# A change to a kernel

A Trainium2 kernel in raw Bass. Each change is traced through the code before it is run; then its result is given, and at the end why.

## The inputs

From the reference program:

~~~python
D_MODEL = 1024
BATCH = 1
SEQ = 2048
DEPTH = 2
CHUNK = 64
N_MIXERS = 2
N_ATTN_LAYERS = (DEPTH + 1) // 2
N_RNN_LAYERS = DEPTH // 2
ATTN_HEADS = 16
ATTN_HEAD_DIM = D_MODEL // ATTN_HEADS
ATTN_WIDTH = ATTN_HEADS * ATTN_HEAD_DIM
Q_BLOCK = 128
RNN_WIDTH = D_MODEL
RNN_BLOCK_WIDTH = 256
RNN_BLOCKS = RNN_WIDTH // RNN_BLOCK_WIDTH
CONV_WIDTH = 4
LRU_C = 8.0
DEEPNORM_ALPHA = (2.0 * DEPTH) ** 0.25
DEEPNORM_BETA = (8.0 * DEPTH) ** -0.25
LN_EPS = 1e-5
kernel_name = "fox_rglru_deepnorm_hybrid"
_drawn_inputs = setup_inputs
def setup_inputs(seed: int = 0) -> dict:
    key = jax.random.key(seed)
    ks = jax.random.split(key, 16)
    nA, nR = N_ATTN_LAYERS, N_RNN_LAYERS
    f32 = jnp.float32
    x = jax.random.normal(ks[0], (BATCH, SEQ, D_MODEL), f32)
    ln_g = 1.0 + 0.02 * jax.random.normal(ks[1], (DEPTH, D_MODEL), f32)
    ln_b = 0.02 * jax.random.normal(ks[2], (DEPTH, D_MODEL), f32)
    attn_w_in = jax.random.normal(ks[3], (nA, D_MODEL, 4 * ATTN_WIDTH + ATTN_HEADS), f32) * D_MODEL ** -0.5
    attn_b_f = jax.random.uniform(ks[4], (nA, ATTN_HEADS), f32, 1.0, 4.0)
    attn_w_out = jax.random.normal(ks[5], (nA, ATTN_WIDTH, D_MODEL), f32) * (ATTN_WIDTH ** -0.5 * DEEPNORM_BETA)
    rnn_w_in = jax.random.normal(ks[6], (nR, D_MODEL, 2 * RNN_WIDTH), f32) * D_MODEL ** -0.5
    rnn_conv_w = jax.random.normal(ks[7], (nR, CONV_WIDTH, RNN_WIDTH), f32) * CONV_WIDTH ** -0.5
    rnn_conv_b = 0.02 * jax.random.normal(ks[8], (nR, RNN_WIDTH), f32)
    rnn_w_a = jax.random.normal(ks[9], (nR, RNN_BLOCKS, RNN_BLOCK_WIDTH, RNN_BLOCK_WIDTH), f32) * RNN_BLOCK_WIDTH ** -0.5
    rnn_b_a = 0.02 * jax.random.normal(ks[10], (nR, RNN_WIDTH), f32)
    rnn_w_i = jax.random.normal(ks[11], (nR, RNN_BLOCKS, RNN_BLOCK_WIDTH, RNN_BLOCK_WIDTH), f32) * RNN_BLOCK_WIDTH ** -0.5
    rnn_b_i = 0.02 * jax.random.normal(ks[12], (nR, RNN_WIDTH), f32)
    a0 = jax.random.uniform(ks[13], (nR, RNN_WIDTH), f32, 0.9, 0.999)
    rnn_lambda = jnp.log(a0) - jnp.log1p(-a0)
    rnn_w_out = jax.random.normal(ks[14], (nR, RNN_WIDTH, D_MODEL), f32) * (RNN_WIDTH ** -0.5 * DEEPNORM_BETA)
    return {
        "x": x, "ln_g": ln_g, "ln_b": ln_b,
        "attn_w_in": attn_w_in, "attn_b_f": attn_b_f, "attn_w_out": attn_w_out,
        "rnn_w_in": rnn_w_in, "rnn_conv_w": rnn_conv_w, "rnn_conv_b": rnn_conv_b,
        "rnn_w_a": rnn_w_a, "rnn_b_a": rnn_b_a, "rnn_w_i": rnn_w_i, "rnn_b_i": rnn_b_i,
        "rnn_lambda": rnn_lambda, "rnn_w_out": rnn_w_out,
    }
def setup_inputs(seed=0):
    import zlib
    import numpy as np
    out = dict(_drawn_inputs(seed))
    spreads = {}
    factors = {'rnn_conv_b': 5.87, 'rnn_b_a': 64.0, 'rnn_b_i': 55.859}
    for name, (base, spread) in spreads.items():
        noise = np.random.default_rng([zlib.crc32(name.encode()), seed]).standard_normal(out[name].shape)
        drawn = base * np.exp(spread * noise) if base else spread * noise
        out[name] = __import__('jax').numpy.asarray(drawn.astype(out[name].dtype))
    for name, factor in factors.items():
        out[name] = (out[name] * factor).astype(out[name].dtype)
    return out
~~~

## The kernel

This version passes the check below. Parts that the changes do not touch are left out, as marked.

~~~python
import itertools
from contextlib import ExitStack
import concourse.bass as bass
from concourse import mybir
P = 128
BANK = 512
ALU = mybir.AluOpType
ACT = mybir.ActivationFunctionType
F32 = mybir.dt.float32
F32R = mybir.dt.float32r
BF16 = mybir.dt.bfloat16
AX_X = mybir.AxisListType.X
# ... lines 13 to 32 left out
def project(nc, stage, x, w, groups, gate_bias=None, cum=None):
# ... lines 34 to 38 left out
    S, D = x.shape
    KC = D // P
    ST = S // P
# ... lines 42 to 44 left out
    RING = 4
# ... lines 46 to 67 left out
    with ExitStack() as ctx:
# ... lines 69 to 117 left out
        def sync(sp, behind):
# ... lines 119 to 132 left out
            def store(t):
# ... lines 134 to 143 left out
                elif kind == "rows":
# ... lines 145 to 192 left out
        def tensor(pe):
            pe.wait_ge(ident_ready, 2)
            def turn(t):
                pe.wait_ge(*slot_sem(t))
                for b in range(2):
                    k = (2 * t + b) % 4
                    wait(pe, high_out, 2 * t + b - 3)
                    wait(pe, low_out, 2 * t + b - 3)
                    for c in range(4):
                        mm = nc.tensor.transpose(tps[k][:, c, :], slot(t)[:, (4 * b + c) * P:(4 * b + c + 1) * P],
                                                 ident[:, :])
                    mm.then_inc(x_turned, 1)
# ... lines 205 to 256 left out
            for t in range(4):
                turn(t)
            for c in range(NS):
                for b in range(4):
                    if b == 3 and c + 1 < NS:
                        turn(4 * c + 7)
# ... lines 263 to 266 left out
                    if b < 3 and c + 1 < NS:
                        turn(4 * c + 4 + b)
# ... lines 269 to 417 left out
        HELD["project"] = {
# ... lines 419 to 425 left out
            "summed": lambda e: (e.wait_ge(f_dve, 6 * NS + 1), e.wait_ge(f_scan, NS)),
# ... lines 427 to 432 left out
def attend(nc, stage, qs, ks, vs, gs, cum, ys):
    pa, ident = HELD.pop("project"), HELD["ident"]
    pa_sync, pa_gpsimd, pa_tensor, pa_scalar, pa_vector = pa["programs"]
    S = qs.shape[2]
# ... lines 437 to 440 left out
    STEPS = 2 * QT
# ... lines 442 to 460 left out
    with ExitStack() as ctx:
# ... lines 462 to 530 left out
        summed = a.sem("summed")
# ... lines 532 to 620 left out
        def gpsimd(pool):
            pa_gpsimd(pool)
            pa["summed"](pool)
# ... lines 624 to 635 left out
            def add_halves(n):
                pool.wait_ge(moved, 2 * n + 2)
                nc.gpsimd.tensor_tensor(att[:, n % AR, :], att[:, n % AR, :], low_sum[:, n % 2, :], ALU.add)\
                    .then_inc(summed, 1)
            def finish(n):
# ... lines 641 to 647 left out
                wait(pool, summed, n + 1)
# ... lines 649 to 657 left out
        def tensor(pe):
            pa_tensor(pe)
            def score(it, s, j):
# ... lines 661 to 664 left out
                elif i == 0 and j == 0:
# ... lines 666 to 675 left out
            def turn(it, s, j):
                if j == 0:
                    wait(pe, probs_ready, it * STEPS + s + 1)
                c = first[s] + j
                wait(pe, low_out, it * CH + c - TB + 1)
                if it == 0 and c == 0:
                    pa["out"](pe)
                for k in range(width(s, j) // P):
                    t0 = (j * PB + k) * P
                    mm = nc.tensor.transpose(tps[c % TB][:, k, :], probs[s % ROWS][:, t0:t0 + P], ident[:, :])
                mm.then_inc(turned, 1)
            def weigh(it, g, lo, hi):
                hp, gh, b = g // GT, g % GT, g % 2
                KT = 2 * gh + 2
                if lo == 0:
# ... lines 691 to 693 left out
                    elif gh == 0:
# ... lines 695 to 710 left out
            def step(it, s, begun):
# ... lines 712 to 723 left out
                for j in range(parts):
                    if order and order[j][0]:
                        turn(t_it, t_s, order[j][1])
                    elif order:
# ... lines 728 to 741 left out
        def scalar(act, beside):
# ... lines 743 to 761 left out
            def move(it, g):
# ... lines 763 to 771 left out
                wait(act, summed, n - 1)
# ... lines 773 to 775 left out
            def step(it, s, begun):
                def at(d, run):
# ... lines 778 to 780 left out
                    elif n < 0 and begun:
# ... lines 782 to 795 left out
        def vector(dve, beside):
# ... lines 797 to 833 left out
            def finish(n):
# ... lines 835 to 841 left out
                dve.wait_ge(summed, n + 1)
# ... lines 843 to 847 left out
            def step(it, s, begun):
                def at(d, run):
# ... lines 850 to 852 left out
                    elif n < 0 and begun:
# ... lines 854 to 890 left out
def recur(nc, stage, us, gs, conv_w, conv_b, w_a, b_a, w_i, b_i, lam, w_out, x1, ln_g, ln_b, out):
# ... lines 892 to 896 left out
    S, D = x1.shape
    ys1 = nc.dram_tensor("y_gated", (2, D, S), F32, kind="Internal").ap()
    KC, ST = D // P, S // P
    NC = S // BANK
    BLOCKS = w_a.shape[0]
    CT = 2
    STEPS = BLOCKS * NC
    STRIPS = 4 * BLOCKS
    TILES = STRIPS * NC
    RING = 4
# ... lines 907 to 924 left out
    turns_after = {4: (0,), 5: (1, 2), 6: (3,), 7: (4,), 8: (5,), 9: (6,), 10: (7,)}
# ... lines 926 to 935 left out
        return strip // 4 * 2 + strip % 2
    def is_gate(strip):
        return strip % 4 >= 2
    def tile_of(strip, c):
        if strip < 2:
            return 2 * c + strip
        return LATE + 2 * c + strip % 2 if strip >= STRIPS - 2 else NC * strip + c
    def chunk_done(c):
        return LATE + 2 * c + 2
    def step_tiles(n):
        if n < STEPS - 4:
            t = NC * (n + 2)
            return (range(t, t + NC), ()) if n < STEPS - 5 else ((t, t + 1), (t + 2, t + 3))
        t = LATE + 2 * (n - STEPS + 4)
        return (t, t + 1), ()
    def load_of(strip):
        return strip + (strip + 1) // 4 - (strip == STRIPS - 1)
    def gate_load_of(j):
        return 5 * j + 3 + (j == BLOCKS - 1)
    with ExitStack() as ctx:
        a = Alloc(nc, ctx, stage)
        xh = a.sb("xh", [P, NC, KC, BANK], F32R)
        with ExitStack() as overlay:
            xl_raw = Alloc(nc, overlay, stage).sb("xl_raw", [P, NC, KC, BANK])
        xl = a.sb("xl", [P, NC, KC, BANK], F32R)
        wst = a.sb("wst", [P, KC, P])
        with ExitStack() as overlay:
            o = Alloc(nc, overlay, stage)
            wh = o.sb("wh", [P, 2, KC, P], F32R)
            wl = o.sb("wl", [P, 2, KC, P], F32R)
        xt1 = a.sb("xt1", [P, RING, D])
        with ExitStack() as overlay:
            o = Alloc(nc, overlay, stage)
            gwh = o.sb("gwh", [P, 2, CT, CT * P], F32R)
            gwl = o.sb("gwl", [P, 2, CT, CT * P], F32R)
        gain = a.sb("gain", [P, D])
        shift = a.sb("shift", [P, D])
        work = a.sb("work", [P, 4, D])
        with ExitStack() as overlay:
            o = Alloc(nc, overlay, stage)
            ya = o.sb("ya", [P, 2, KC, YW], F32R)
            yb = o.sb("yb", [P, 2, KC, YW], F32R)
        with ExitStack() as overlay:
            again = Alloc(nc, overlay, stage).sb("again", [P, RING, D])
        u = a.sb("u", [P, CT, HALO + BANK])
        uc = [a.sb(f"uc{i}", [P, CT, BANK]) for i in range(2)]
        gate = a.sb("gate", [P, CT, BANK])
        uh = a.sb("uh", [P, CT, BANK], F32R)
        ul = a.sb("ul", [P, CT, BANK], F32R)
        stg = a.sb("stg", [P, RING, BANK])
        carry = a.sb("carry", [P, CT])
        rows = a.sb("rows", [NPAR * KT, P])
        par = a.sb("par", [P, NPAR, KT])
        decay = a.sb("decay", [P, KT])
        ndecay = a.sb("ndecay", [P, KT])
        tiny = a.sb("tiny", [P, 8, KT])
        stats = a.sb("stats", [P, 2, DH, 6])
        mean_var = a.sb("mean_var", [P, 2, 2])
        rstd = a.sb("rstd", [P, 2, 2])
        banks = [a.ps(f"banks{i}", [P, 2, BANK]) for i in range(4)]
        r_, i_, a_, q_ = (work[:, k, :].rearrange("p (t s) -> p t s", t=CT) for k in range(4))
        yl, yh = a_.bitcast(F32R), q_.bitcast(F32R)
        def psum(t):
            return banks[t % RING // 2][:, t % 2, :]
        def gps(k, t):
            return banks[2 + k][:, t, :]
# ... lines 1002 to 1007 stand in the diff
        def m_weights(r, l, c, h):
            return chunk((xh, xl)[l], 2 * (1 - r) + c // 4)[:, 2 * (c % 4) + h, :]
        def m_block(r, t, c):
            return chunk(t, 2 * (1 - r) + c // 4)[:, 2 * (c % 4):2 * (c % 4) + 2, :]
        def whole(t, k):
            return chunk(t, k).rearrange("p c s -> p (c s)").rearrange("p (l c s) -> p l c s", l=2, c=KC)
        def m_rows(r, j):
            if r == 0 and j >= 4:
                return (ya, yb)[j % 2][:, :, :, :]
            return whole((xh, xl)[j % 2], 2 * r + j % 4 // 2)
        def residual(r, n):
            return (work, xt1)[r][:, n % RING, :]
        y_first = [a.sem(f"y_first{i}") for i in range(WP)]
        y_loaded = [a.sem(f"y_loaded{i}") for i in range(4)]
        r_loaded = [a.sem(f"r_loaded{i}") for i in range(RING)]
        m_stored = [a.sem(f"m_stored{i}") for i in range(RING)]
        m_loaded = [a.sem(f"m_loaded{i}") for i in range(WP)]
        p_loaded, m_high, m_split, m_products, summed, stat, rooted_rows, inverted, normed, gained, shifted = (
            a.sem(n) for n in ("p_loaded", "m_high", "m_split", "m_products", "summed", "stat", "rooted_rows", "inverted",
                               "normed", "gained", "shifted"))
        last_shifted = a.sem("last_shifted")
        loaded_again = a.sem("loaded_again")
        w_loaded = a.sem("w_loaded")
        rows_loaded = a.sem("rows_loaded")
        u_loaded = a.sem("u_loaded")
        g_loaded = a.sem("g_loaded")
        stored = [a.sem(f"stored{i}") for i in range(RING)]
        y_stored = a.sem("y_stored")
        clear = a.sem("clear")
        par_turned = a.sem("par_turned")
        par_ready = a.sem("par_ready")
        par_act = a.sem("par_act")
        par_own = a.sem("par_own")
        decay_ready = a.sem("decay_ready")
        x_turned = a.sem("x_turned")
        high_out = a.sem("high_out")
        low_out = a.sem("low_out")
        w_high = a.sem("w_high")
        w_split = a.sem("w_split")
        products = a.sem("products")
        evac = a.sem("evac")
        tapped = a.sem("tapped")
        convolved = a.sem("convolved")
        u_split = a.sem("u_split")
        gates = a.sem("gates")
        sig = a.sem("sig")
        decayed = a.sem("decayed")
        squared = a.sem("squared")
        inputs = a.sem("inputs")
        rest = a.sem("rest")
        rooted = a.sem("rooted")
        fed = a.sem("fed")
        scanned = a.sem("scanned")
        carried = a.sem("carried")
        gated = a.sem("gated")
        y_split = a.sem("y_split")
        block = ctx.enter_context(nc.Block())
        def stored_through(engine, t):
            for s in range(RING):
                wait(engine, stored[s], 16 * ((t - s) // RING + 1) if t >= s else 0)
        def features(n):
            return slice(n // NC * CT, n // NC * CT + CT)
        def positions(n, back=0):
            return slice(n % NC * BANK - back, (n % NC + 1) * BANK)
        def column(v, n, t):
            k = n // NC * CT + t
            return v[:, k:k + 1]
        @block.sync
        def _(sp):
# ... lines 1077 to 1086 left out
            def load_residual(r, n):
                sp.dma_start(residual(r, n), m_x[r][n * P:(n + 1) * P, :]).then_inc(r_loaded[n % RING], 16)
            def load_gain(r):
                for v, row in zip((gain, shift), m_ln[r]):
                    sp.dma_start(v[:, :], row.partition_broadcast(P)).then_inc(p_loaded, 16)
            def store_rows(r, n):
                sp.wait_ge(shifted, ST * r + n + 1)
                sp.dma_start(m_out[r][n * P:(n + 1) * P, :], residual(r, n)).then_inc(m_stored[n % RING], 16)
            def load_weights(half):
                sp.wait_ge(products, chunk_done(half))
                for c in range(4 * half, 4 * half + 4):
                    sp.dma_start(m_block(1, xl_raw, c), m_w[1][:, c, :].rearrange("p (h d) -> p h d", h=DH))\
                        .then_inc(m_loaded[c // CP], 16)
            def load_strip(strip):
                col = (D if is_gate(strip) else 0) + row_tile(strip) * P
                wait(sp, w_split, load_of(strip))
                sp.dma_start(wst[:, :, :], w_v[:, :, col:col + P]).then_inc(w_loaded, 16)
            def load_gate_weights(j):
                wait(sp, w_split, gate_load_of(j))
                raws = wst[:, :, :].rearrange("p c f -> p (c f)").rearrange("p (g c d) -> p g c d", g=2, c=CT)
                for g, w in enumerate((w_a, w_i)):
                    sp.dma_start(raws[:, g, :, :], w[j].rearrange("(c p) d -> p c d", p=P)).then_inc(w_loaded, 16)
            def store_tile(t):
                strip, c = place(t)
                dst = gs if is_gate(strip) else us
                f = row_tile(strip) * P
                sp.wait_ge(evac, t + 1)
                sp.dma_start(dst[f:f + P, c * BANK:(c + 1) * BANK], stg[:, t % RING, :]).then_inc(stored[t % RING], 16)
            def load_u(n):
                wait(sp, convolved, n * HALO * CT)
                if n == 0:
                    sp.wait_ge(x_turned, 2 * (KEPT + RING))
                stored_through(sp, tile_of(n // NC * 4 + 1, n % NC))
                if n % NC == 0:
                    sp.dma_start(u[:, :, HALO:], u_v[:, features(n), positions(n)]).then_inc(u_loaded, 16)
                else:
                    sp.dma_start(u[:, :, :], u_v[:, features(n), positions(n, HALO)]).then_inc(u_loaded, 16)
            def load_gate(n):
                wait(sp, y_split, 2 * n)
                stored_through(sp, tile_of(n // NC * 4 + 3, n % NC))
                sp.dma_start(gate[:, :, :], g_v[:, features(n), positions(n)]).then_inc(g_loaded, 16)
            def store_y(n):
                for k, y in enumerate((yh, yl)):
                    sp.wait_ge(y_split, 2 * n + 1 + k)
                    sp.dma_start(y_v[k, :, features(n), positions(n)], raw(y)).then_inc(y_stored, 16)
            def load_first_weights(c):
                sp.dma_start(m_block(0, xl_raw, c), m_w[0][:, c, :].rearrange("p (h d) -> p h d", h=DH))\
                    .then_inc(m_loaded[c // CP], 16)
            def load_first_y(c):
                for j in range(2):
                    sp.dma_start(raw(m_rows(0, j)[:, :, c, :]), m_y[0][:, :, c, j * YW:(j + 1) * YW])\
                        .then_inc(y_first[c // CP], 16)
            def behind(n):
                if n == GROUPS - 15:
                    at["scored"](sp)
                    for c in range(2):
                        load_first_weights(c)
                if n == GROUPS - 12:
                    at["weighed"](sp, GROUPS - at["half"])
                    for c in range(2, 4):
                        load_first_weights(c)
                if n == GROUPS - 8:
                    at["last_scored"](sp)
                    at["stored"](sp, GROUPS - 17)
                    for c in range(4):
                        load_first_y(c)
                if n == GROUPS - 5:
                    at["weighed"](sp, GROUPS)
                    at["turned"](sp)
                    for c in range(4, KC):
# ... lines 1157 to 1167 stand in the diff
            r0 = 0
            for v in (conv_w, conv_b, b_a, b_i, lam):
                src = v.rearrange("k (t p) -> (k t) p", p=P)
                sp.dma_start(rows[r0:r0 + src.shape[0], :], src).then_inc(rows_loaded, 16)
                r0 += src.shape[0]
            load_strip(0)
            for j in range(4, 6):
                load_y(0, j)
            for n in range(ST - RING):
                store_rows(0, n)
                if n < KEPT:
                    sp.wait_ge(x_turned, 2 * n + 2)
                sp.wait_ge(m_stored[n % RING], 16 * (n // RING + 1))
                load_residual(0, n + RING)
                if n == 5:
                    load_strip(1)
                if n in (6, 8):
                    load_y(0, n // 2 + 3)
            sp.wait_ge(m_products, ST - 2)
            for n in range(KEPT, KEPT + RING):
                sp.dma_start(again[:, n % RING, :], x1[n * P:(n + 1) * P, :]).then_inc(loaded_again, 16)
            for n in range(ST - RING, ST):
                store_rows(0, n)
            for t in range(EARLY):
                store_tile(t)
                if t == 3:
                    load_strip(2)
            load_u(0)
            load_gate_weights(0)
            load_strip(3)
            for n in range(STEPS):
                before, behind = step_tiles(n)
                tiles = (*before, *behind)
                new_block = (n + 1) % NC == 0
                if n + 1 < STEPS and not new_block:
                    load_u(n + 1)
                if n == STEPS - 2:
                    load_y(1, 0)
                for k, t in enumerate(tiles):
                    store_tile(t)
                    if k == 0:
                        if n + 1 < STEPS and new_block:
                            load_u(n + 1)
                        if n:
                            load_gate(n - 1)
                        if n + 4 < STRIPS and not new_block:
                            load_strip(n + 4)
                        if n + 4 < STRIPS and new_block:
                            if n + 5 < STRIPS:
                                load_gate_weights((n + 1) // NC)
                            else:
                                load_strip(n + 4)
                    if n and k == min(2, len(tiles) - 1):
                        if n == STEPS - 2:
                            load_y(1, 1)
                        if n == STEPS - 1:
                            for m in range(RING):
                                load_residual(1, m)
                        store_y(n - 1)
                        if n == STEPS - 4 or n == STEPS - 3:
                            load_weights(n - STEPS + 4)
                if n + 4 < STRIPS and new_block:
                    if n + 5 < STRIPS:
                        load_strip(n + 4)
                    else:
                        load_gate_weights((n + 1) // NC)
            load_gate(STEPS - 1)
            for j in range(2, 4):
                load_y(1, j)
            sp.wait_ge(gates, STEPS)
            load_gain(1)
            for n in range(ST - 1):
                store_rows(1, n)
                if n + RING < ST:
                    sp.wait_ge(m_stored[n % RING], 16 * (ST // RING + n // RING + 1))
                    load_residual(1, n + RING)
                if n == 0:
                    store_y(STEPS - 1)
                if n in (1, 3, 4, 5):
                    load_y(1, {1: 4, 3: 5, 4: 6, 5: 7}[n])
            for h in range(DH):
                cols = slice(h * BANK, (h + 1) * BANK)
                sp.wait_ge(last_shifted, h + 1)
                sp.dma_start(m_out[1][(ST - 1) * P:ST * P, cols], residual(1, ST - 1)[:, cols])\
                    .then_inc(m_stored[(ST - 1) % RING], 16)
            for s in range(RING):
                sp.wait_ge(m_stored[s], 16 * (2 * (ST // RING) + (1 if s == (ST - 1) % RING else 0)))
        @block.gpsimd
        def _(pool):
            def scale_rows(r, n):
                m = ST * r + n
                pool.wait_ge(normed, m + 1)
                nc.gpsimd.tensor_tensor(residual(r, n), residual(r, n), gain[:, :], ALU.mult).then_inc(gained, 1)
                pool.wait_ge(gained, m + 1)
                nc.gpsimd.tensor_tensor(residual(r, n), residual(r, n), shift[:, :], ALU.add).then_inc(shifted, 1)
            at_gpsimd(pool)
            pool.wait_ge(p_loaded, 32)
            for n in range(ST):
                scale_rows(0, n)
            pool.wait_ge(x_turned, 2 * (KEPT + RING))
            for j in range(BLOCKS):
                wait(pool, convolved, j * NC * HALO * CT)
                nc.gpsimd.memset(u[:, :, 0:HALO], 0.0).then_inc(clear, 1)
            pool.wait_ge(p_loaded, 64)
            for n in range(ST - 1):
                scale_rows(1, n)
        @block.tensor
        def _(pe):
            def part(r, n, c, halves=range(DH)):
                for h in halves:
                    for k, (l, w) in enumerate(((0, 0), (0, 1), (1, 0))):
                        mm = nc.tensor.matmul(m_psum(r, n)[:, h, :], m_rows(r, n // 2)[:, l, c, n % 2 * P:(n % 2 + 1) * P],
                                              m_weights(r, w, c, h), start=(c == 0 and k == 0),
                                              stop=(c == KC - 1 and k == 2))
                return mm
            def merge_tile(r, n):
                j = n // 2
                pe.wait_ge(y_loaded[j % 4], 16 * (j // 4 + (1 if r or j % 4 >= 2 else 0) + (r * (1 if j % 4 < 2 else 2))))
                if r == 0:
# ... lines 1287 to 1294 stand in the diff
                            mm = part(r, n, c, (h,))
                        mm.then_inc(m_products, 1)
                    return
                for c in range(KC):
                    if r and n == 0:
                        pe.wait_ge(m_split, KC + c + 1)
                    mm = part(r, n, c)
                mm.then_inc(m_products, 1)
            def turn(t):
                if KEPT <= t < KEPT + RING:
                    pe.wait_ge(loaded_again, 16 * RING)
                    src = again[:, t % RING, :]
                else:
                    pe.wait_ge(shifted, t + 1)
                    src = residual(0, t)
                for b in range(2):
                    k = (2 * t + b) % 4
                    wait(pe, high_out, 2 * t + b - 3)
                    wait(pe, low_out, 2 * t + b - 3)
                    for c in range(4):
                        mm = nc.tensor.transpose(tps(k)[:, c, :], src[:, (4 * b + c) * P:(4 * b + c + 1) * P], ident[:, :])
                    mm.then_inc(x_turned, 1)
            def project_tile(t):
                strip, c = place(t)
                pe.wait_ge(w_split, load_of(strip) + 1)
                wait(pe, evac, t - RING + 1)
                if t < RING:
                    pe.wait_ge(summed, ST - 1 + t // 2)
                if t < EARLY:
                    pe.wait_ge(high_out, 8 * c + 8)
                    pe.wait_ge(low_out, 8 * c + 8)
                b = strip % 2
                for k in range(KC):
                    for m, (wt, xt) in enumerate(((wh, xh), (wh, xl), (wl, xh))):
                        mm = nc.tensor.matmul(psum(t), wt[:, b, k, :], chunk(xt, c)[:, k, :],
                                              start=(k == 0 and m == 0), stop=(k == KC - 1 and m == 2))
                mm.then_inc(products, 1)
            def gate_products(n):
                pe.wait_ge(w_split, gate_load_of(n // NC) + 1)
                pe.wait_ge(u_split, 2 * n + 2)
                wait(pe, sig, 2 * CT * n)
                for k in range(2):
                    for t in range(CT):
                        for c in range(CT):
                            for m, (wt, ut) in enumerate(((gwh, uh), (gwh, ul), (gwl, uh))):
                                mm = nc.tensor.matmul(gps(k, t), wt[:, k, c, t * P:(t + 1) * P], ut[:, c, :],
                                                      start=(c == 0 and m == 0), stop=(c == CT - 1 and m == 2))
                mm.then_inc(gates, 1)
            at_tensor(pe)
            for c in range(KC):
                pe.wait_ge(m_split, c + 1)
                pe.wait_ge(y_first[c // CP], 32 * CP)
                for n in range(RING):
                    if c == 0 and n == 0:
                        at["scores_out"](pe)
                        at["low_out"](pe)
                    if c == 0 and n == RING - 1:
                        at["moved"](pe)
                    mm = part(0, n, c)
                    if c == KC - 1:
# ... lines 1355 to 1369 stand in the diff
                    turn(k)
            for n in range(STEPS):
                before, behind = step_tiles(n)
                for t in before:
                    project_tile(t)
                if n == STEPS - 1:
                    merge_tile(1, 0)
                gate_products(n)
                for t in behind:
                    project_tile(t)
            for n in range(1, ST):
                merge_tile(1, n)
        TAP, CB, BA, BI, LAM = 0, CONV_WIDTH, CONV_WIDTH + 1, CONV_WIDTH + 2, CONV_WIDTH + 3
        T_ABS, T_EXP, T_ONE, T_LN, T_DIFF, T_SAME, T_REC, T_SP = range(8)
        @block.scalar
        def _(act):
            def weights_high(r, c):
                act.wait_ge(m_loaded[c // CP], 16 * CP * (r + 1))
                nc.scalar.activation(m_block(r, xh, c), m_block(r, xl_raw, c), ACT.Copy).then_inc(m_high, 1)
            def deviation(r, n):
                act.wait_ge(stat, (ST * r + n + 1) * (DH + 2))
                nc.scalar.activation(rstd[:, n % 2, 0:1], mean_var[:, n % 2, 1:2], ACT.Sqrt).then_inc(rooted_rows, 1)
            def high(t):
                for b in range(2):
                    act.wait_ge(x_turned, 2 * t + b + 1)
                    nc.scalar.activation(chunk(xh, t // 4)[:, 4 * b:4 * b + 4, t % 4 * P:(t % 4 + 1) * P],
                                         tps((2 * t + b) % 4), ACT.Copy).then_inc(high_out, 1)
            def evacuate(t):
                strip, _ = place(t)
                wait(act, stored[t % RING], 16 * (t // RING))
                act.wait_ge(products, t + 1)
                nc.scalar.activation(stg[:, t % RING, :], psum(t), ACT.Silu if is_gate(strip) else ACT.Copy)\
                    .then_inc(evac, 1)
            def tap(n):
                act.wait_ge(u_loaded, 16 * (n + 1))
                wait(act, inputs, n - 1)
                wait(act, u_split, 2 * n - 2)
                for t in range(CT):
                    nc.scalar.activation(uc[n % 2][:, t, :], u[:, t, HALO:], ACT.Identity, bias=column(par[:, CB, :], n, t),
                                         scale=column(par[:, CONV_WIDTH - 1, :], n, t)).then_inc(tapped, 1)
            def nonlinear(n):
                act.wait_ge(gates, n + 1)
                if n == 0:
                    act.wait_ge(decay_ready, 2)
                    act.wait_ge(x_turned, 2 * ST)
                    for s in range(RING):
                        act.wait_ge(m_stored[s], 16 * (ST // RING))
                wait(act, gated, n)
                for k, (v, bias) in enumerate(((r_, BA), (i_, BI))):
                    for t in range(CT):
                        nc.scalar.activation(v[:, t, :], gps(k, t), ACT.Sigmoid, bias=column(par[:, bias, :], n, t))\
                            .then_inc(sig, 1)
                if n == STEPS - 3:
                    for c in range(CP * 2):
                        weights_high(1, c)
                act.wait_ge(sig, 2 * CT * n + CT)
                wait(act, y_stored, 32 * n)
                for t in range(CT):
                    nc.scalar.activation(a_[:, t, :], r_[:, t, :], ACT.Exp, scale=column(ndecay, n, t)).then_inc(decayed, 1)
                act.wait_ge(decayed, 2 * CT * n + CT)
                for t in range(CT):
                    nc.scalar.activation(r_[:, t, :], r_[:, t, :], ACT.Tanh, scale=column(decay, n, t)).then_inc(decayed, 1)
                nc.scalar.activation(q_, a_, ACT.Square).then_inc(squared, 1)
            def root(n):
                act.wait_ge(rest, n + 1)
                nc.scalar.activation(r_, r_, ACT.Sqrt).then_inc(rooted, 1)
# ... lines 1436 to 1441 left out
            for n in range(ST):
                if n == RING + 1:
                    act.wait_ge(par_ready, 1)
# ... lines 1445 to 1447 left out
                if n == RING + 2:
                    act.wait_ge(par_ready, 2)
                    nc.scalar.activation(tiny[:, T_LN, :], tiny[:, T_ONE, :], ACT.Ln).then_inc(par_act, 1)
                for t in turns_after.get(n, ()):
                    high(t)
                deviation(0, n)
            for t in range(EARLY):
                evacuate(t)
                for k in turns_early.get(t, ()):
# ... lines 1457 to 1486 left out
        def _(dve):
# ... lines 1488 to 1497 left out
            def add_rows(r, n):
                m, b = ST * r + n, n % 2
                dve.wait_ge(r_loaded[n % RING], 16 * (m // RING + 1))
                dve.wait_ge(m_products, m + 1)
                row = residual(r, n).rearrange("p (h d) -> p h d", h=DH)
                nc.vector.scalar_tensor_tensor(out=row, in0=row, scalar=ALPHA, in1=m_psum(r, n)[:, :, :],
                                               op0=ALU.mult, op1=ALU.add).then_inc(summed, 1)
                dve.wait_ge(summed, m + 1)
                for h in range(DH):
                    nc.vector.bn_stats(stats[:, b, h, :], row[:, h, :]).then_inc(stat, 1)
                dve.wait_ge(stat, m * (DH + 2) + DH)
                nc.vector.bn_aggr(mean_var[:, b, :], stats[:, b, :, :]).then_inc(stat, 1)
                dve.wait_ge(stat, m * (DH + 2) + DH + 1)
                nc.vector.tensor_scalar(mean_var[:, b, 1:2], mean_var[:, b, 1:2], LN_EPS, None, ALU.add)\
                    .then_inc(stat, 1)
# ... lines 1513 to 1519 left out
            def last_rows():
# ... lines 1521 to 1524 left out
                for h in range(DH):
                    dve.wait_ge(m_products, m + h + 1)
                    nc.vector.scalar_tensor_tensor(out=halves[:, h, :], in0=halves[:, h, :], scalar=ALPHA,
                                                   in1=m_psum(1, n)[:, h, :], op0=ALU.mult, op1=ALU.add).then_inc(summed, 1)
                    dve.wait_ge(summed, m + h + 1)
# ... lines 1530 to 1565 left out
            def convolve(n):
                for k in range(HALO):
                    for t in range(CT):
                        if k == 0:
                            dve.wait_ge(tapped, n * CT + t + 1)
                            if n % NC == 0:
                                dve.wait_ge(clear, n // NC + 1)
                        else:
                            dve.wait_ge(convolved, (n * HALO + k - 1) * CT + t + 1)
# ... lines 1575 to 1577 left out
            def split_u(n):
                dve.wait_ge(convolved, (n + 1) * HALO * CT)
                wait(dve, gates, n)
                nc.vector.tensor_copy(uh[:, :, :], uc[n % 2][:, :, :]).then_inc(u_split, 1)
                dve.wait_ge(u_split, 2 * n + 1)
                nc.vector.tensor_tensor(ul[:, :, :], uc[n % 2][:, :, :], raw(uh[:, :, :]), ALU.subtract).then_inc(u_split, 1)
            def feed(n):
                dve.wait_ge(sig, 2 * CT * (n + 1))
                nc.vector.tensor_tensor(i_, i_, uc[n % 2][:, :, :], ALU.mult).then_inc(inputs, 1)
            def remainder(n):
                dve.wait_ge(squared, n + 1)
                dve.wait_ge(decayed, 2 * CT * (n + 1))
                nc.vector.scalar_tensor_tensor(out=r_, in0=q_, scalar=1.0, in1=r_, op0=ALU.add, op1=ALU.mult)\
                    .then_inc(rest, 1)
            def scan(n):
                dve.wait_ge(rooted, n + 1)
                dve.wait_ge(inputs, n + 1)
                nc.vector.tensor_tensor(i_, i_, r_, ALU.mult).then_inc(fed, 1)
                dve.wait_ge(fed, n + 1)
                if n % NC:
                    dve.wait_ge(carried, n)
                for t in range(CT):
                    nc.vector.tensor_tensor_scan(i_[:, t, :], a_[:, t, :], i_[:, t, :], carry[:, t:t + 1] if n % NC else 0.0,
                                                 ALU.mult, ALU.add).then_inc(scanned, 1)
                dve.wait_ge(scanned, CT * (n + 1))
                nc.vector.tensor_copy(carry[:, :], i_[:, :, BANK - 1:BANK].rearrange("p t s -> p (t s)")).then_inc(carried, 1)
                dve.wait_ge(g_loaded, 16 * (n + 1))
                nc.vector.tensor_tensor(gate[:, :, :], gate[:, :, :], i_, ALU.mult).then_inc(gated, 1)
                dve.wait_ge(gated, n + 1)
                nc.vector.tensor_copy(yh, gate[:, :, :]).then_inc(y_split, 1)
                dve.wait_ge(y_split, 2 * n + 1)
                nc.vector.tensor_tensor(yl, gate[:, :, :], raw(yh), ALU.subtract).then_inc(y_split, 1)
            def parameters():
                own(nc.vector.tensor_scalar(T(T_DIFF), T(T_ONE), -1.0, None, ALU.add))
                own(nc.vector.tensor_scalar(T(T_SAME), T(T_DIFF), 0.0, None, ALU.is_equal))
                own(nc.vector.tensor_tensor(T(T_DIFF), T(T_DIFF), T(T_SAME), ALU.add))
                own(nc.vector.reciprocal(T(T_REC), T(T_DIFF)))
                dve.wait_ge(par_act, 3)
                own(nc.vector.tensor_tensor(T(T_SAME), T(T_LN), T(T_SAME), ALU.add))
                own(nc.vector.tensor_tensor(T(T_REC), T(T_REC), T(T_SAME), ALU.mult))
                own(nc.vector.tensor_tensor(T(T_REC), T(T_REC), T(T_EXP), ALU.mult))
                own(nc.vector.tensor_scalar(T(T_SP), par[:, LAM, :], -1.0, 0.0, ALU.mult, ALU.max))
                own(nc.vector.tensor_tensor(T(T_SP), T(T_SP), T(T_REC), ALU.add))
                nc.vector.tensor_scalar(decay[:, :], T(T_SP), LRU_C, None, ALU.mult).then_inc(decay_ready, 1)
                nc.vector.tensor_scalar(ndecay[:, :], T(T_SP), -LRU_C, None, ALU.mult).then_inc(decay_ready, 1)
            def beside(s):
                if s >= 2 * ST - 4:
                    weights_low(0, s - 2 * ST + 4)
            at_vector(dve, beside)
            for c in range(4, KC):
                weights_low(0, c)
            for n in range(ST):
                add_rows(0, n)
                if n == RING:
                    dve.wait_ge(par_turned, 1)
                    nc.vector.tensor_copy(par[:, :, :], gps(1, 1)[:, 0:NPAR * KT].rearrange("p (k t) -> p k t", k=NPAR))\
                        .then_inc(par_ready, 1)
                if n == RING + 1:
                    dve.wait_ge(par_act, 2)
                    nc.vector.tensor_scalar(T(T_ONE), T(T_EXP), 1.0, None, ALU.add).then_inc(par_ready, 1)
                    dve.wait_ge(par_ready, 2)
                for t in turns_after.get(n, ()):
                    low(t)
                norm_rows(0, n)
                if n in (7, 10):
                    split_strip((n - 7) // 3)
                if n == 12:
                    parameters()
            for t in range(EARLY):
                for k in turns_early.get(t, ()):
                    low(k)
            split_strip(2)
            dve.wait_ge(shifted, ST)
            split_gate_weights(0)
            convolve(0)
            for n in range(STEPS):
# ... lines 1654 to 1660 stand in the diff
                    feed(n - 1)
                    if n == STEPS - NC:
                        split_gate_weights(BLOCKS - 1)
                    if n == STEPS - 2:
                        for c in range(CP * 2):
                            weights_low(1, c)
# ... lines 1667 to 1677 stand in the diff
            add_rows(1, 1)
            scan(STEPS - 1)
            norm_rows(1, 1)
            for n in range(2, ST - 1):
                add_rows(1, n)
                norm_rows(1, n)
            last_rows()
_INS = ["x", "ln_g", "ln_b", "attn_w_in", "attn_b_f", "attn_w_out", "rnn_w_in", "rnn_conv_w", "rnn_conv_b",
        "rnn_w_a", "rnn_b_a", "rnn_w_i", "rnn_b_i", "rnn_lambda", "rnn_w_out"]
def build(nc, t, out):
    _, S, D = t["x"].shape
    x = t["x"].rearrange("b s d -> (b s) d")
    out = out.rearrange("b s d -> (b s) d")
    def dram(name, shape):
        return nc.dram_tensor(name, shape, F32, kind="Internal").ap()
    qs, ks, ys = (dram(n, (2, D, S)) for n in ("q_halves", "k_halves", "y_halves"))
    vs = dram("v_halves", (S, HEADS, 2 * HEAD_DIM))
    gs, us = dram("gate_path", (D, S)), dram("u_path", (D, S))
    cum = dram("forget_sums", (4, HEADS, S))
    x1 = dram("x1", (S, D))
    n = D // STRIP
    project(nc, "pa", x, t["attn_w_in"][0], [("split", 0, n, qs), ("split", D, n, ks), ("rows", 2 * D, n, vs),
                                              ("silu", 3 * D, n, gs)], t["attn_b_f"][0], cum)
    attend(nc, "at", qs, ks, vs, gs, cum, ys)
    merge(nc, "ma", ys, t["attn_w_out"][0], x, t["ln_g"][0], t["ln_b"][0], x1)
    project(nc, "pr", x1, t["rnn_w_in"][0], [("plain", 0, n, us), ("silu", D, n, gs)])
    recur(nc, "re", us, gs, t["rnn_conv_w"][0], t["rnn_conv_b"], t["rnn_w_a"][0], t["rnn_b_a"], t["rnn_w_i"][0],
          t["rnn_b_i"], t["rnn_lambda"], t["rnn_w_out"][0], x1, t["ln_g"][1], t["ln_b"][1], out)
def kernel(**inputs):
    import numpy as _np
    import concourse.bacc as _bacc
    from concourse import mybir as _mybir
    from concourse.bass_utils import run_bass_kernel_spmd as _run
    nc = _bacc.Bacc("TRN2", target_bir_lowering=False, num_devices=1)
    arrays, args = {}, {}
    for name in _INS:
        v = _np.ascontiguousarray(inputs[name])
        arrays[f"in_{name}"] = v
        args[name] = nc.dram_tensor(f"in_{name}", v.shape, _mybir.dt.from_np(v.dtype), kind="ExternalInput").ap()
    out = nc.dram_tensor("out", inputs["x"].shape, F32, kind="ExternalOutput").ap()
    build(nc, args, out)
    r = _run(nc, [arrays], core_ids=[0])
    return r.results[0]["out"]
~~~

## The check

Each version is built for the chip and then run in the instruction-level simulator with its race detector on. The run must end, and the outputs must be finite and agree with the reference within bounds. A version can fail by a data race, a semaphore race, a deadlock, NaN or inf, wrong values, a read of memory that it has not written, or a refusal by the build. The simulator fills memory that was never written with NaN and refuses most reads of bytes that still belong to an earlier tile.

## Change 1, to the kernel above

~~~diff
--- before.py
+++ after.py
@@ -1002,6 +1002,8 @@
         def tps(k):
             return gps(k // 2, k % 2).rearrange("p (c t) -> p c t", c=4)
         def m_psum(r, n):
+            if r and n > 2:
+                return banks[(2, 3, 1, 0)[(n - 3) % 4]]
             return banks[n if r == 0 and n < 4 else n % 2]
         def chunk(t, k):
             return t[:, ((2, 3, 0, 1) if t is xh else (0, 1, 3, 2))[k], :, :]
@@ -1157,11 +1159,11 @@
                         load_first_weights(c)
                         if c < KC - 1:
                             load_first_y(c)
-                    for m in range(RING):
-                        load_residual(0, m)
             at_sync(sp, behind)
             at["stored"](sp, GROUPS - 1)
             load_first_y(KC - 1)
+            for m in range(RING):
+                load_residual(0, m)
             load_gain(0)
             for j in range(2, 4):
                 load_y(0, j)
@@ -1287,8 +1289,12 @@
                     pe.wait_ge(summed, (n - 4 if n < 6 else n - 2) + 1)
                 elif n < 2:
                     pe.wait_ge(evac, LATE + 2 * NC - 2 + 2 * n)
+                elif n == 2:
+                    pe.wait_ge(summed, ST + 1)
+                elif n < 5:
+                    pe.wait_ge(sig, 2 * CT * STEPS)
                 else:
-                    pe.wait_ge(summed, ST + n - 1)
+                    pe.wait_ge(summed, ST + n - 3)
                 if r and n == ST - 1:
                     for h in range(DH):
                         for c in range(KC):
@@ -1355,15 +1361,15 @@
                         mm.then_inc(m_products, 1)
             for n in range(RING, ST):
                 merge_tile(0, n)
+                for t in turns_after.get(n, ()):
+                    if t == 1:
+                        pe.wait_ge(par_ready, 1)
+                    turn(t)
                 if n == RING:
                     pe.wait_ge(rows_loaded, 80)
                     pe.wait_ge(summed, RING)
                     nc.tensor.transpose(gps(1, 1)[:, 0:NPAR * KT], rows[:, :], ident[0:NPAR * KT, 0:NPAR * KT])\
                         .then_inc(par_turned, 1)
-                for t in turns_after.get(n, ()):
-                    if t == 1:
-                        pe.wait_ge(par_ready, 1)
-                    turn(t)
             for t in range(EARLY):
                 project_tile(t)
                 for k in turns_early.get(t, ()):
@@ -1654,7 +1660,8 @@
                 if n == STEPS - 1:
                     for c in range(CP * 2, KC):
                         weights_low(1, c)
-                split_u(n)
+                if n + 2 != STEPS:
+                    split_u(n)
                 if n + 3 < STRIPS:
                     split_strip(n + 3)
                 if n:
@@ -1667,11 +1674,14 @@
                     remainder(n - 1)
                 if n + 1 < STEPS:
                     convolve(n + 1)
+                if n + 3 == STEPS:
+                    split_u(n + 1)
+                if n + 1 == STEPS:
+                    add_rows(1, 0)
                 if n:
                     scan(n - 1)
                 if (n + 1) % NC == 0 and n + 1 < STEPS - NC:
                     split_gate_weights((n + 1) // NC)
-            add_rows(1, 0)
             norm_rows(1, 0)
             feed(STEPS - 1)
             remainder(STEPS - 1)
~~~

### Trace

1. Hunks in order.
   - `m_psum`: for r=1, n>2 the tile goes to `banks[(2,3,1,0)[(n-3)%4]]` instead of `banks[n % 2]`.
   - Sync: the four `load_residual(0, m)` (into `work`, `r_loaded`) move from `behind(GROUPS-5)` to after `at_sync` and `load_first_y(KC - 1)`.
   - `merge_tile`: r=1 waits become n=2: `summed` ST+1, n=3,4: `sig` 2*CT*STEPS, n≥5: `summed` ST+n-3.
   - PE: the turns after `merge_tile(0, n)` now precede the parameter transpose into `gps(1, 1)` and its waits.
   - DVE: `split_u(14)` moves from the start of trip 14 to trip 13, after `convolve(14)`.
   - DVE: `add_rows(1, 0)` moves from after the loop to trip 15, before `scan(14)`.

2. Constants: S=2048, ST=16, KC=8, NC=4, STEPS=16, CT=2, DH=2, HALO=3. `step_tiles(11)` covers 52..55, so LATE is 56 and the last tiles are 62 and 63. Each `banks[i]` is two PSUM banks; `psum(t)` uses `banks[0]` and `banks[1]`, `gps(k, t)` uses `banks[2+k]`.

3. New bank map for r=1. n=0→0, 1→1, 2→0, 3→2, 4→3, 5→1, 6→0, 7→2, ..., 11→2, 15→2.
   - n=2 reuses `banks[0]` from n=0: `summed` 17 is `add_rows(1, 0)`. Freed.
   - n=3,4 take the gate banks: `sig` 64 is 16 trips of four sigmoids, so every read of `gps` is complete.
   - n=5 follows n=1: `summed` 18 is `add_rows(1, 1)`. n=7 follows n=3: 20 is `add_rows(1, 3)`. n=15 follows n=11: 28 is `add_rows(1, 11)`.
   The reader uses the same `m_psum`, and `last_rows` reads `m_psum(1, n)` too. The counts match the map.

4. Can the `sig` 64 wait deadlock? `nonlinear(15)` needs `gates` 16 and `gated` 15. `gate_products(15)` is issued before `merge_tile(1, 1)`, and `scan(14)` does not need merge 3. It does not block.

5. Residual loads moved later. Readers are `add_rows(0, n)` through `r_loaded[n % RING]` at 16, after `at_vector`; the printed `beside` only runs `weights_low(0, ...)`, which takes nothing from `work`. The earlier waits in `behind` stay ahead of the loads on the same queue. Later loads only narrow the reuse hazard on `work`.

6. Trip 13: `split_u(14)` waits `convolved` 90 and `gates` 14. `gate_products(13)` needs `u_split` 28 (made at the start of trip 13), `sig` 52 from `nonlinear(12)`, and tiles 58 and 59. Project 59 needs `evac` 56. `tap(14)` needs `load_u(14)`, issued after `store_tile(57)` waited for `evac` 58, so that is already met. `nonlinear(12)` needs `gated` 12 from `scan(11)`, trip 12. Nothing printed in this chain up to `gates` 14 needs `scan(12)`. `uh`/`ul` are overwritten only after `gates` 14, and the `u_split` order 29, 30 is kept.

7. Trip 15: can `add_rows(1, 0)` block `scan(14)`? It waits `r_loaded[0]` 80 and `m_products` 17. The load follows `store_tile(63)`, so it needs `evac` 64. The ACT step loop is left out, but `nonlinear(15)` itself waits `y_stored` 480, from `store_y(14)`, which sync issues after `store_tile(63)`; hence `evacuate(63)` must precede it in the passing code. `merge_tile(1, 0)` precedes `gate_products(15)` and takes `evac` 62 plus `m_split` values made at the start of trips 14 and 15. `xt1` overlays `wh`/`wl`, whose last matmul is before `evac` 64. No cycle appears.

8. The PE reorder, with n=RING=4. `turns_after[4]` is `(0,)`. Old order: `merge_tile(0, 4)`, `wait_ge(summed, RING)`, parameter transpose, `turn(0)`. New order: `merge_tile(0, 4)`, `turn(0)`, then `wait_ge(summed, RING)`. What does `turn(0)` write? b=0,1 gives k=0,1, and `tps(0)`, `tps(1)` are `gps(0, 0)`, `gps(0, 1)`: both halves of `banks[2]`. The parameter output in `banks[3]` is not touched by it, and `par_ready` 1 still guards `turn(1)`, which takes k=2,3.

9. Who used `banks[2]` before? `m_psum(0, 2)` is `banks[2]`, since `n if r == 0 and n < 4`. Its reader is DVE `add_rows(0, 2)`, `in1=m_psum(r, n)[:, :, :]`, raising `summed` to 3. Question: does any remaining wait before `turn(0)` imply `summed` 3?
   - `merge_tile(0, 4)` waits `summed` (4-4)+1 = 1, and `y_loaded[2]` for `load_y(0, 2)`. That load is issued on sync before any `store_rows`; its body is left out, but it is only a y load.
   - In `turn(0)`, `high_out` and `low_out` targets are -3 and -2, which are met at once.
   - `shifted` 1 remains. KEPT cannot be 0, because `again` is loaded only after `m_products` ST-2, so the turn reads `residual(0, 0)`.

10. `shifted` 1 comes from Pool `scale_rows(0, 0)`, behind `normed` 1. The DVE loop is `add_rows(0, 0)`, `norm_rows(0, 0)`, `add_rows(0, 1)`, `norm_rows(0, 1)`, `add_rows(0, 2)`. So `normed` 1 arises from row 0's norm, which precedes `add_rows(0, 2)` and cannot certify it. The removed protection was exactly `pe.wait_ge(summed, RING)`, which covered rows 2 and 3.

11. Could PE order rescue it? PE order only puts the transpose after its own matmuls of row 2; it says nothing of a DVE read. The Trainium skill's PSUM page says TensorE writing while VectorE reads one bank × quadrant is a collision, with no arbitration, and guarding must be by bank. Both sides cover all 128 partitions and both halves of `banks[2]`. The transpose can overwrite row tile 2's sums before or while DVE reads them.

12. Deadlock from the same swap? `turn(0)` needs only row 0; the parameter transpose then needs `summed` 4, reached in DVE trip 3. DVE trip 4 waits `par_turned` after `add_rows(0, 4)`, whose matmuls are already issued. It proceeds. At n=5, `turn(1)` and `turn(2)` come after the `summed` 4 wait, so the hole is limited to `turn(0)`.

13. Weighing: the bank rotation, the `split_u` move and the `add_rows(1, 0)` move close. The unordered pair is `turn(0)` writing `banks[2]` against `add_rows(0, 2)` reading it. A race detector should report it before any value comparison; wrong values would be the secondary symptom. The expectation is a data race.

Verdict before the run: it fails with a data race (chance of passing: 6 in 100).

### Result

The version failed with a data race.

~~~text
PsumBankConflict: PSUM bank conflict (core 0): PE WRITE(re_banks2) and the earlier DVE READ(re_banks2) both use PSUM bank 4, partitions 0-31, and nothing orders them: the earlier instruction is DVE instruction #1810 and engine PE is only synchronized with DVE instructions through #1802.
Prior Instruction I-28013 : DVE TensorScalarPtr wait:S[re_m_products]>=3 out=[dt.float32@re_work_set+2048:[[4096, 128], [1, 1024]]] in=[dt.float32@re_work_set+2048:[[4096, 128], [1, 1024]], 1.4142135623730951, dt.float32@re_banks2_set:[[1024, 128], [1, 1024]]] op0=AluOpType.mult reverse0=False op1=AluOpType.add reverse1=False apply_transpose=False is_tensor_scalar_addr=False is_scalar_tensor_tensor=True is_tensor_tensor_scan=False negate_second_output=False  update:S[re_summed]++1
Current Instruction I-16347 :  PE Matmult wait:S[re_shifted]>=1 out=[dt.float32@re_banks2_set:[[1024, 128], [1, 128]]] in=[dt.float32@ident_set:[[128, 128], [1, 128]], dt.float32@re_work_set:[[4096, 128], [1, 128]]] start_tensor_calc=True stop_tensor_calc=True is_transpose=True tile_size=(128, 128) tile_position=(0, 0) 
~~~

## Trying a fix

Steps 8 to 11 found this fault. I-16347, held only by `re_shifted` at 1, is `turn(0)` writing `banks[2]`. I-28013, after `re_m_products` 3, is `add_rows(0, 2)` reading it. The repair must supply `summed` 3 before `turn(0)`, keeping it ahead of the parameter transpose.

~~~diff
--- before.py
+++ after.py
@@ -1363,4 +1363,6 @@
                 merge_tile(0, n)
                 for t in turns_after.get(n, ()):
+                    if t == 0:
+                        pe.wait_ge(summed, RING - 1)
                     if t == 1:
                         pe.wait_ge(par_ready, 1)
~~~

`summed` 3 comes from `add_rows(0, 2)`, the last reader of both halves of `banks[2]`; rows 0 to 2 need only matmuls already issued, so the wait cannot close a cycle. `banks[3]` stays behind `summed` 4 before the parameter transpose and `turn(1)`. What remains is a fault hidden later: the new banks for r=1, the early `split_u(14)` or `add_rows(1, 0)`. Their printed counts agree, but some ACT and DVE lines are left out. Chance of passing: 88 in 100.

The patched version passed the check.

The pass confirms that a wait for `summed` 3 before `turn(0)` closes the race; the patched version was not run on a chip. It cures the fault, giving up any overlap of `turn(0)` with the read of `banks[2]` in `add_rows(0, 2)`. "held only by" is false: `merge_tile(0, 4)` also waits, among others for `summed` 1. "need only matmuls already issued" is false too: `r_loaded` is needed, and the left-out `norm_rows` runs between.

## Why change 1 failed

Before the change, `pe.wait_ge(summed, RING)` stood ahead of `turn(0)` on the PE queue and covered row tiles 0 to 3. The deciding rule is the Trainium skill's PSUM page: accesses of two engines to one bank × quadrant must be guarded by semaphore, because the hardware does not arbitrate. A chip could be harmed, by a collision or by sums overwritten before they are read; not run.

The trace in hindsight. The verdict before the run was right. Steps 8 to 10 decided it.

Step 7 is false where it puts the `m_split` values "at the start of trips 14 and 15": the trip 14 ones come after `feed(n - 1)`, so only those of trip 15 are at the start. Its conclusion is unaffected.

Step 10 rested on the left-out `norm_rows`, step 7 partly on the left-out ACT loop, and step 5 on the waits that `behind` calls, such as `at["weighed"]`, whose bodies are left out. The pass of the patched version settles, in the simulator, the doubts of steps 3 to 7 and 12.

To carry over. When two blocks on one engine's queue swap places, list the waits inside the block that used to come first and check, for each piece of memory the other block reads or writes, whether one of them was its only guard against another engine's conflicting access; in PSUM, count any two accesses to one bank and quadrant as conflicting.
